# A change to a kernel

A Trainium2 kernel in raw Bass for eight cores. Each change is traced through the code before it is run; then its result is given, and at the end why.

## The inputs

From the reference program:

~~~python
D_MODEL = 1024
BATCH = 8
SEQ = 2048
DEPTH = 2
SG_WIDTH = D_MODEL // 2
SG_CHUNK = 128
SG_GROUPS = 4
CV_WIDTH = D_MODEL // 2
CV_KERNEL = 31
HEAD_DIM = 64
N_Q_HEADS = D_MODEL // 2 // HEAD_DIM
N_KV_HEADS = N_Q_HEADS // 4
Q_WIDTH = N_Q_HEADS * HEAD_DIM
KV_WIDTH = N_KV_HEADS * HEAD_DIM
WINDOW = 128
ROPE_THETA = 10000.0
SC_WIDTH = D_MODEL // 2
SC_KERNEL = 3
N_BRANCH = 4
BRANCH_WIDTH = D_MODEL // 2
D_FF = -(-8 * D_MODEL // (3 * 256)) * 256
EPS = 1e-6
_PROJ_WIDTHS = (2 * SG_WIDTH, 2 * CV_WIDTH, Q_WIDTH, KV_WIDTH, KV_WIDTH, 3 * SC_WIDTH, N_BRANCH * D_MODEL)
PROJ_WIDTH = sum(_PROJ_WIDTHS)
PROJ_SPLITS = tuple(sum(_PROJ_WIDTHS[:i + 1]) for i in range(len(_PROJ_WIDTHS) - 1))
kernel_name = "hybrid_gated_four_mixer_block"
def setup_inputs(seed: int = 0) -> dict:
    key = jax.random.key(seed)
    ks = jax.random.split(key, 24)
    f32 = jnp.float32
    nrm = lambda k, shape, scale: jax.random.normal(k, shape, f32) * scale
    gain = lambda k, shape: 1.0 + 0.02 * jax.random.normal(k, shape, f32)
    return {
        "x": nrm(ks[0], (BATCH, SEQ, D_MODEL), 1.0),
        "norm_mix": gain(ks[1], (DEPTH, D_MODEL)),
        "w_in": nrm(ks[2], (DEPTH, D_MODEL, PROJ_WIDTH), D_MODEL ** -0.5),
        "sg_ln_g": gain(ks[3], (DEPTH, SG_WIDTH)),
        "sg_ln_b": nrm(ks[4], (DEPTH, SG_WIDTH), 0.02),
        "sg_w": nrm(ks[5], (DEPTH, SG_GROUPS, SG_CHUNK, SG_CHUNK), SG_CHUNK ** -0.5),
        "sg_b": 1.0 + nrm(ks[6], (DEPTH, SG_GROUPS, SG_CHUNK), 0.1),
        "cv_w": nrm(ks[7], (DEPTH, CV_KERNEL, CV_WIDTH), CV_KERNEL ** -0.5),
        "cv_b": nrm(ks[8], (DEPTH, CV_WIDTH), 0.02),
        "cv_ln_g": gain(ks[9], (DEPTH, CV_WIDTH)),
        "cv_ln_b": nrm(ks[10], (DEPTH, CV_WIDTH), 0.02),
        "attn_sinks": nrm(ks[11], (DEPTH, N_Q_HEADS), 1.0),
        "sc_w": nrm(ks[12], (DEPTH, SC_KERNEL, SC_WIDTH), SC_KERNEL ** -0.5),
        "w_branch": nrm(ks[13], (DEPTH, N_BRANCH, BRANCH_WIDTH, D_MODEL), BRANCH_WIDTH ** -0.5),
        "w_out": nrm(ks[14], (DEPTH, D_MODEL, D_MODEL), 0.5 * D_MODEL ** -0.5),
        "norm_ffn": gain(ks[15], (DEPTH, D_MODEL)),
        "w_gate_up": nrm(ks[16], (DEPTH, D_MODEL, 2 * D_FF), D_MODEL ** -0.5),
        "w_down": nrm(ks[17], (DEPTH, D_FF, D_MODEL), D_FF ** -0.5),
        "norm_final": gain(ks[18], (D_MODEL,)),
    }
~~~

## The kernel

This version passes the check below. Parts that the changes do not touch are left out, as marked.

~~~python
import contextlib
import itertools
import numpy as np
import concourse.bass as bass
import concourse.mybir as mybir
from concourse.bass_utils import run_bass_kernel_spmd
F32 = mybir.dt.float32
BF16 = mybir.dt.bfloat16
AF = mybir.ActivationFunctionType
ALU = mybir.AluOpType
AX = mybir.AxisListType
D = 1024
S = 2048
NB = 512
HT = 1024
NL = 2
NP = 4
# ... lines 18 to 50 left out
def _host_layout(inp, layers):
# ... lines 52 to 54 left out
    for l in layers:
        wl = inp["w_in"][l][:, perm]
        slots = []
        for i, (o, g) in enumerate(zip(WIN_OFF, WIN_GROUPS)):
# ... lines 59 to 80 left out
    for i, l in enumerate(layers):
# ... lines 82 to 168 left out
        before = self.free[i]
# ... lines 170 to 174 left out
def _tap_order():
    order = sorted((k + 17 * c, c, k) for c in range(4) for k in range(31))
    return [(c, k) for _, c, k in order]
def _taps_beside(u):
    return 2 if u % 4 else 3
def _weight_plan():
# ... lines 181 to 183 left out
    for i, name in enumerate(("cf0", "sc0", "cf1", "kv")):
        plan[(0, name)] = (i, None)
    for H in range(NP):
# ... lines 187 to 189 left out
            put(0, "sc1", (0, "cf1"))
        else:
            for name, old in (("sc0", "d4"), ("kv", "d5"), ("u", "d6"), ("q", "d7")):
                put(H, name, (H - 1, old))
            put(H, "sc1", (H, "sc0"))
        for name, old in (("gv", "kv"), ("sc2", "u"), ("sc3", "q"), ("b0", "gv"), ("g0", "sc1"), ("g1", "sc2"), ("b1", "sc3"),
                          ("g2", "g0"), ("b2", "b0"), ("g3", "g1"), ("g4", "g2"), ("b3", "b1"), ("g5", "g3"), ("g6", "g4"),
                          ("bc", "b2"), ("g7", "g5"), ("gc0", "g6"), ("gc1", "g7"), ("o0", "b3"), ("o1", "gc0")):
            put(H, name, (H, old))
        if H + 1 < NP:
            put(H + 1, "cf0", (H, "bc"))
# ... lines 201 to 207 stand in the diff
            put(H, "d%d" % i, (H, "gu%d" % (i + 7)) if i < 4 else (H, "d%d" % (i - 4)))
    return plan
def _pieces(H, j):
    if H + 1 == NP and j >= 4:
        return ((0, NB), (NB, 256), (NB + 256, 256))
    return ((0, NB), (NB, NB))
def _finished(H, name):
    if name[:2] == "cf":
        return ("glu_a", H, 1 + 2 * int(name[2]), 1)
    if name[:2] == "sc":
        return ("sc_b", H, int(name[2]), 1)
# ... lines 219 to 230 left out
    if name == "bc":
# ... lines 232 to 240 left out
def _program(nc, known):
# ... lines 242 to 261 left out
    def shaped(flat, shape):
# ... lines 263 to 265 left out
        return flat.rearrange("p (%s) -> p %s" % (names, names), **{"d%d" % i: n for i, n in enumerate(shape)})
# ... lines 267 to 352 left out
    def first(H):
# ... lines 354 to 356 left out
    def lone(H, t):
        return first(H) and t < 2
# ... lines 359 to 362 left out
    FIN = ((6, 7), (4, 5), (0, 1), (2, 3))
    def pe_program():
# ... lines 365 to 376 left out
        def norm1(H, b):
            p = take(("n1", H, b), ("n1_ln", H, b))
            pe.wait_ge(*ev("n1_a", H, b))
            pe.matmul(bank(p), lhsT=onesb, rhs=SA[b], start=True, stop=False)
            pe.wait_ge(*ev("n1_sq", H, b, 7))
            pe.matmul(bank(p), lhsT=onesb, rhs=HB[hb.at(("n1", H, b, 7))], start=False, stop=True).then_inc(*done("n1_mm", H, b))
# ... lines 383 to 386 left out
        def glu(H, c, b, ready=None):
# ... lines 388 to 397 left out
        def conv(c, b, k0, k1):
            if k0 == 0:
                pe.wait_ge(*ev("glu_y", 0, c, b))
                pe.wait_ge(*ev("diag", c))
                take(("cv", c, b), ("cv_y", c, b))
            p = bank(banks.place[("cv", c, b)])
            for k in range(k0, k1):
                ins = pe.matmul(p, lhsT=diag[c][:, k, :], rhs=yglu[:, c, b * NB + k:b * NB + k + NB], start=k == 0, stop=k == 30)
            if k1 == 31:
                ins.then_inc(*done("cv_mm", c, b))
        def conv_pair(c, b):
# ... lines 409 to 414 stand in the diff
            pe.matmul(bank(p), lhsT=onesb, rhs=wtril.rearrange("p g t -> p (g t)"), start=True, stop=True).then_inc(*done("t1_mm", l))
        def short(H, c, b):
            w = weight(H, "sc%d" % c)
            if b == 0:
                pe.wait_ge(*w_ev(H, "sc%d" % c))
            p = take(("sc_c", H, c, b), ("sc_cg", H, c, b))
            dense(bank(p), w, 384, 0, xr(H, b)).then_inc(*done("sc_c", H, c, b))
            p = take(("sc_h", H, c, b), ("sc_pr", H, c, b))
            dense(bank(p), w, 384, 128, xr(H, b)).then_inc(*done("sc_h", H, c, b))
            p = take(("sc_b", H, c, b), ("sc_y", H, c, b))
            dense(bank(p), w, 384, 256, xr(H, b)).then_inc(*done("sc_b", H, c, b))
# ... lines 426 to 471 left out
        def scores(H, t):
# ... lines 473 to 475 left out
            for e in range(2):
# ... lines 477 to 480 left out
                k0 = i * 192 + (3 - nr) * 256
                kv = KA[(H + 1) % 2][hh][:, k0:k0 + nr * 256].rearrange("p (r c) -> p r c", r=nr)[:, :, 0:64]
# ... lines 483 to 493 left out
        def weighted(H, t):
# ... lines 495 to 499 left out
            for e in range(2):
# ... lines 501 to 504 left out
                for i, (v, s) in enumerate(terms):
# ... lines 506 to 509 left out
        def attend(H, s):
            if 0 <= s - 2 < 16:
                weighted(H, s - 2)
            if 0 <= s - 1 < 16:
                turns(H, s - 1)
            if s < 16:
                scores(H, s)
        def merge(H, j, b, ni):
            y, ready = ((yA, ("mix_y", H, 3, 1)), (yD, ("sc_y", H, 3, 1)), (yC, ("cl_y", H, 1, 3)))[ni]
            if b == 0 and ni == 0:
                pe.wait_ge(*w_ev(H, "g%d" % j))
            g = take(("mg_g", H, j, b, ni), ("mg_s", H, j, b, ni))
            dense(bank(g), weight(H, "g%d" % j), 384, ni * 128, xr(H, b)).then_inc(*done("mg_g", H, j, b, ni))
            if b == 0 and ni == 0 and j % 2 == 0:
                pe.wait_ge(*w_ev(H, "b%d" % (j // 2)))
            if j == 0 and b == 0:
                pe.wait_ge(*ev(*ready))
# ... lines 527 to 542 stand in the diff
            if j == 0:
                for k in range(8):
                    pe.wait_ge(*ev("ml_x", H, k, b))
            p = take(("wo", H, j, b), ("wo_x", H, j, b))
            dense(bank(p), weight(H, "o%d" % (j // 4)), 512, j % 4 * 128, lambda k: mergedT[:, k, cols(b)]).then_inc(*done("wo_mm", H, j, b))
        def norm2(H, b):
            p = take(("n2", H, b), ("n2_ln", H, b))
            pe.wait_ge(*ev("n2_a", H, b))
            pe.matmul(bank(p), lhsT=onesb, rhs=SA[b], start=True, stop=False)
            pe.wait_ge(*ev("n2_sq", H, b, 7))
            pe.matmul(bank(p), lhsT=onesb, rhs=HB[hb.at(("n2", H, b, 7))], start=False, stop=True).then_inc(*done("n2_mm", H, b))
        def up(H, f, b, ready=False):
# ... lines 555 to 574 left out
        def channel_norm(H, b):
# ... lines 576 to 586 left out
        def norm_out(H, i, n):
            p = bank(take(("ny", H, i), ("ny_ln", H, i)), (n,))
            pe.wait_ge(*ev("yp_a" if H == 2 else "ny_a", H, i))
            pe.matmul(p, lhsT=onesb, rhs=SA[i % 2][:, 0:n], start=True, stop=False)
            pe.wait_ge(*ev("ny_sq", H, i, 7))
            pe.matmul(p, lhsT=onesb, rhs=HB[hb.at(("ny", H, i, 7))][:, 0:n], start=False, stop=True).then_inc(*done("ny_mm", H, i))
        def begin():
# ... lines 594 to 599 left out
            for i, k0 in enumerate(range(0, 31, 8)):
                conv(0, 0, k0, min(k0 + 8, 31))
                if i:
                    norm1_part(1, 2 * i - 2)
                conv(1, 0, k0, min(k0 + 8, 31))
# ... lines 605 to 611 left out
            short(0, 0, 0)
            short(0, 0, 1)
            pe.wait_ge(*w_ev(0, "cf1"))
            glu(0, 2, 0)
            glu(0, 3, 0)
            table1(0)
            conv_pair(2, 0)
            glu(0, 2, 1)
            glu(0, 3, 1)
            conv_pair(2, 1)
        def mixers(H):
# ... lines 623 to 630 stand in the diff
                keys_turn(H, b)
            for i in range(8):
                gate_u(H, i)
                if i:
                    query_turn(H, i - 1)
                query(H, i)
            gate_v(H, 0)
            query_turn(H, 7)
# ... lines 639 to 646 stand in the diff
            if H == 0:
                channel_norm(H, 1)
            short(H, 2, 0)
            for g in range(2):
# ... lines 651 to 686 stand in the diff
                glu(H + 1, 0, 0, 0)
                glu(H + 1, 0, 1, 1)
                glu(H + 1, 1, 0)
                norm2(H, 1)
                glu(H + 1, 1, 1)
                pe.wait_ge(*w_ev(H + 1, "cf1"))
                for c in range(2, 4):
                    for b in range(2):
                        glu(H + 1, c, b)
                for f in range(22):
                    for b in range(2):
                        up(H, f, b, f == 0)
# ... lines 699 to 708 stand in the diff
            for j in range(8):
                for b in range(2):
                    down(H, j, b * NB, NB)
                    if j == 4 and b == 1 and H == 1:
# ... lines 713 to 720 stand in the diff
                    down(H, j, b * NB, NB)
            for c0, n in _pieces(H, 4):
                for j in range(4, 8):
                    down(H, j, c0, n)
                    if c0 == NB and j in (5, 6):
                        norm_out(H, j - 5, 256)
                    if c0 > NB and j == 6:
                        norm_out(H, 2, 256)
            norm_out(H, 3, 256)
        begin()
        for H in range(NP):
            mixers(H)
            tail(H)
            if H + 1 < NP:
# ... lines 735 to 737 left out
    def act_program():
# ... lines 739 to 759 left out
        def n1_square(H, b, k):
# ... lines 761 to 771 left out
        def n1_root(H, b):
            ac.wait_ge(*(ev("n1_mm", H, b) if H else ev("n1_s", b, 7)))
            inverse_root("n1", H, b, rs[b], bank(banks.at(("n1", H, b))), 1.0 / D)
        def n2_square(H, b, k):
            freed = ("n2_d", H, b, max(k, 1)) if k < 6 else (("n2_a", H, b) if k == 6 else ("n2_mm", H, b))
            ac.wait_ge(*ev("wo_x", H, k, b))
            s = fresh_half(("n2", H, b, k), freed)
            ac.activation(out=s, in_=xcur[:, k, cols(b)], func=AF.Square).then_inc(*done("n2_sq", H, b, k))
# ... lines 780 to 795 left out
        def short(H, c, b):
            ac.wait_ge(*ev("sc_c", H, c, b))
            cg = fresh(("sc_cg", H, c, b), ("sc_pr", H, c, b))
            ac.copy(out=cg, in_=bank(banks.at(("sc_c", H, c, b)))).then_inc(*done("sc_cg", H, c, b))
            ac.wait_ge(*ev("sc_pr", H, c, b))
            a = fresh(("sc_ac", H, c, b), ("sc_y", H, c, b))
            ac.activation(out=a, in_=pr[b][:, 2:2 + NB], func=AF.Identity,
                          scale=sm_of(H)[:, SM_SCW + c * 3 + 2:SM_SCW + c * 3 + 3]).then_inc(*done("sc_ac", H, c, b))
# ... lines 804 to 811 left out
        def values(H, b):
            if b == 0:
                ac.wait_ge(*ev("vp_0", H))
            if b == 1 and not first(H):
# ... lines 816 to 833 left out
        def channel_square(H, b, c):
            freed = ("cl_d", H, b, max(c, 1)) if c < 2 else (("cl_a", H, b) if c == 2 else ("cl_2", H, b))
            ac.wait_ge(*(ev("conv_y", H, c) if H else ev("cv_y", c, b)))
            s = fresh_half(("cl", H, b, c), freed)
            ac.activation(out=s, in_=yC[:, c, cols(b)], func=AF.Square).then_inc(*done("cl_sq", H, b, c))
        def channel_mean(H, b):
            ac.wait_ge(*ev("cl_1", H, b))
            m = fresh(("cl", H, b), ("cl_c", H, b, 3))
            ac.activation(out=m, in_=bank(banks.at(("cl_1", H, b))), func=AF.Identity, scale=1.0 / 512).then_inc(*done("cl_mean", H, b))
        def channel_root(H, b):
            ac.wait_ge(*ev("cl_var", H, b))
            inverse_root("cl", H, b, rs[b], rs[b], 1.0)
        def channel_out(H, b):
            tables(SILUS)
            for c in range(4):
                ac.wait_ge(*ev("cl_ct", H, b, c))
                ac.activation(out=yC[:, c, cols(b)], in_=FD[fd.at(("cl", H, b, c))], func=AF.Silu,
                              bias=sm_of(H)[:, SM_CVLB + c:SM_CVLB + c + 1],
                              scale=sm_of(H)[:, SM_CVG + c:SM_CVG + c + 1]).then_inc(*done("cl_y", H, b, c))
        def soft(H, t, e):
# ... lines 854 to 869 left out
        def turned(H, t):
            s0 = 2 if lone(H, t) else 0
            ac.wait_ge(*ev("att_t", H, t))
            ac.copy(out=PT[t % 4][:, s0:6, :], in_=bank(banks.at(("att_t", H, t)), (6, 128), BF16)[:, s0:6, :]).then_inc(*done("att_pt", H, t))
        def attended(H, t):
            n, hh = divmod(t, 2)
            ac.wait_ge(*ev("att_o", H, t))
            ac.copy(out=yAt[:, hh * 2:hh * 2 + 2, n * 128:(n + 1) * 128].rearrange("p g (e t) -> p e g t", e=2),
                    in_=bank(banks.at(("att_o", H, t)), (2, 2, 64))).then_inc(*done("att_y", H, t))
# ... lines 879 to 883 left out
        def merge_last(H, j, b):
            tables(EXPS, GELUS, SILUS)
            ac.wait_ge(*ev("ml_g", H, j, b))
            s = fresh(("ml", H, j, b), ("ml_m", H, j, b))
            ac.activation(out=s, in_=bank(banks.at(("ml_g", H, j, b))), func=AF.Tanh, scale=0.5).then_inc(*done("ml_s", H, j, b))
        def up(H, f, b):
            tables(SILUS)
            ac.wait_ge(*ev("up_g", H, f, b))
            s = fresh(("up", H, f, b), ("up_y", H, f, b))
            ac.activation(out=s, in_=bank(banks.at(("up_g", H, f, b))), func=AF.Silu).then_inc(*done("up_s", H, f, b))
# ... lines 894 to 904 left out
        def ny_root(H, i):
            n = NB if H == 2 else 256
            r = rs[i] if H == 2 else rs[i // 2][:, i % 2 * 256:i % 2 * 256 + 256]
            ac.wait_ge(*ev("ny_mm", H, i))
            inverse_root("ny", H, i, r, bank(banks.at(("ny", H, i)), (n,)), 1.0 / D)
        def begin():
            ac.wait_ge(*ev("ones"))
            for k in range(8):
                n1_square(0, 0, k)
            n1_root(0, 0)
            glu(0, 0, 0)
            n1_square(0, 1, 0)
            n1_square(0, 1, 1)
            glu(0, 1, 0)
            for k in range(2, 8):
                n1_square(0, 1, k)
            n1_root(0, 1)
            conv_out(0, 0)
            conv_out(1, 0)
            glu(0, 0, 1)
            glu(0, 1, 1)
            conv_out(0, 1)
            conv_out(1, 1)
            short(0, 0, 0)
            short(0, 0, 1)
            glu(0, 2, 0)
            glu(0, 3, 0)
# ... lines 932 to 945 stand in the diff
            for b in range(2):
                key(H, b)
                values(H, b)
# ... lines 949 to 1028 stand in the diff
                glu(H + 1, 0, 1)
                glu(H + 1, 1, 0)
                n2_root(H, 1)
                glu(H + 1, 1, 1)
                for c in range(2, 4):
                    for b in range(2):
                        glu(H + 1, c, b)
                order = _tap_order()
                taps = 12
                for f in range(22):
                    for b in range(2):
                        up(H, f, b)
                        for c, k in order[taps - _taps_beside(2 * f + b - 1):taps]:
                            if k == 30:
                                conv_done(H + 1, c)
# ... lines 1044 to 1054 stand in the diff
            N = H + 1
            for b in range(2):
                for c in range(3):
                    channel_square(N, b, c)
            conv_done(N, 3)
            for b in range(2):
                channel_square(N, b, 3)
            if H == 2:
                ny_square(H, 0, 0)
                ny_square(H, 1, 0)
                ny_square(H, 0, 1)
            channel_mean(N, 0)
            channel_root(N, 0)
            channel_mean(N, 1)
            channel_out(N, 0)
# ... lines 1070 to 1074 left out
            channel_root(N, 1)
            channel_out(N, 1)
# ... lines 1077 to 1080 left out
        def downs_last():
# ... lines 1082 to 1090 left out
            ny_root(H, 0)
            ny_square(H, 2, 6)
            ny_root(H, 1)
# ... lines 1094 to 1096 left out
            ny_root(H, 2)
            ny_square(H, 3, 7)
            ny_root(H, 3)
        begin()
        for H in range(NP):
            mixers(H)
            tail(H)
            if H + 1 < NP:
# ... lines 1105 to 1107 left out
    def dve_program():
# ... lines 1109 to 1142 left out
        def n1_add(H, b, k):
# ... lines 1144 to 1153 left out
        def n1_scale(H, b, k):
            if k == 0:
                ve.wait_ge(*ev("n1_rs", H, b))
            stt(XN[H % 2][:, k, cols(b)], xsrc(H, b)[:, k, :], sm_of(H)[:, SM_NMIX + k:SM_NMIX + k + 1], rs[b],
                ALU.mult, ALU.mult).then_inc(*done("n1_x", H, b, k))
        def n2_add(H, b, k):
# ... lines 1160 to 1169 left out
        def n2_scale(H, b, k):
            if k == 0:
                ve.wait_ge(*ev("n2_rs", H, b))
            stt(XN[H % 2][:, k, cols(b)], xcur[:, k, cols(b)], sm_of(H)[:, SM_NFFN + k:SM_NFFN + k + 1], rs[b],
                ALU.mult, ALU.mult).then_inc(*done("n2_x", H, b, k))
        def glu_edge(H):
            ve.wait_ge(*ev("n1_x", H, 0 if H == 0 else 1, 7))
            if first(H):
# ... lines 1178 to 1231 left out
        def short_edge(H, c, b):
# ... lines 1233 to 1236 left out
            if first(H) and b == 0:
# ... lines 1238 to 1241 left out
        def short_mul(H, c, b):
            ve.wait_ge(*ev("sc_h", H, c, b))
            ve.wait_ge(*ev("sc_cg", H, c, b))
            tt(pr[b][:, 2:2 + NB], bank(banks.at(("sc_h", H, c, b))), FA[fa.at(("sc_cg", H, c, b))], ALU.mult).then_inc(*done("sc_pr", H, c, b))
        def short_keep(H, c, b):
            ve.wait_ge(*ev("sc_pr", H, c, b))
            ve.tensor_copy(out=phist[:, c, :], in_=pr[b][:, NB:NB + 2]).then_inc(*done("sc_k", H, c, b))
        def short_taps(H, c, b):
            ac = FA[fa.at(("sc_ac", H, c, b))]
            w = SM_SCW + c * 3
            ve.wait_ge(*ev("sc_ac", H, c, b))
            stt(ac, pr[b][:, 1:1 + NB], sm_of(H)[:, w + 1:w + 2], ac, ALU.mult, ALU.add).then_inc(*done("sc_t", H, c, b))
            ve.wait_ge(*ev("sc_t", H, c, b))
            stt(ac, pr[b][:, 0:NB], sm_of(H)[:, w:w + 1], ac, ALU.mult, ALU.add).then_inc(*done("sc_u", H, c, b))
        def short_out(H, c, b):
            ve.wait_ge(*ev("sc_b", H, c, b))
            ve.wait_ge(*ev("sc_u", H, c, b))
            tt(yD[:, c, cols(b)], FA[fa.at(("sc_ac", H, c, b))], bank(banks.at(("sc_b", H, c, b))), ALU.mult).then_inc(*done("sc_y", H, c, b))
        def short(H, c, b):
            short_edge(H, c, b)
            short_mul(H, c, b)
            short_keep(H, c, b)
            short_taps(H, c, b)
            short_out(H, c, b)
# ... lines 1266 to 1335 left out
        def soft_max(H, t):
# ... lines 1337 to 1347 left out
        def soft_scale(H, t):
# ... lines 1349 to 1372 left out
        def merge_last(H, j, b):
            ve.wait_ge(*ev("ml_s", H, j, b))
            ve.wait_ge(*ev("ml_b", H, j, b))
            m = fresh(("ml", H, j, b), ("ml_x", H, j, b))
            stt(m, FA[fa.at(("ml", H, j, b))], 1.0, bank(banks.at(("ml_b", H, j, b))), ALU.add, ALU.mult).then_inc(*done("ml_m", H, j, b))
        def output(H, j, b):
            ve.wait_ge(*(ev("xd%d" % j, H) if b and j >= 4 else ev("xc%d" % j, H)))
            ve.wait_ge(*ev("wo_mm", H, j, b))
            stt(xcur[:, j, cols(b)], bank(banks.at(("wo", H, j, b))), 0.5, xcur[:, j, cols(b)], ALU.mult, ALU.add).then_inc(*done("wo_x", H, j, b))
        def up(H, f, b):
            ve.wait_ge(*ev("up_s", H, f, b))
            ve.wait_ge(*ev("up_u", H, f, b))
            tt(gT[:, f, cols(b)], bank(banks.at(("up_u", H, f, b))), FA[fa.at(("up", H, f, b))], ALU.mult).then_inc(*done("up_y", H, f, b))
        def down(H, j, c0, n=NB):
# ... lines 1387 to 1392 left out
        def channel_mean(H, b):
# ... lines 1394 to 1403 left out
        def channel_scale(H, b):
            ve.wait_ge(*ev("cl_rs", H, b))
            ve.wait_ge(*ev("cl_c", H, b, 3))
            for c in range(4):
                ct = FD[fd.at(("cl", H, b, c))]
                tt(ct, ct, rs[b], ALU.mult).then_inc(*done("cl_ct", H, b, c))
# ... lines 1410 to 1414 left out
        def ny_add(i, j):
# ... lines 1416 to 1429 left out
        def final_pair(b, js):
            for j in js:
                final(2, b, b * NB, NB, j)
        def begin():
            setup()
            diagonal(0)
            for k in range(8):
                n1_scale(0, 0, k)
# ... lines 1438 to 1442 left out
            diagonal(3)
            for k in range(8):
                n1_scale(0, 1, k)
            glu(0, 0, 1)
            glu(0, 1, 1)
            mask(0)
            short(0, 0, 0)
            short(0, 0, 1)
            glu(0, 2, 0)
            glu(0, 3, 0)
            offsets(0)
# ... lines 1454 to 1459 stand in the diff
                fill_queries(0, r)
            for r in range(2):
                fill_keys(0, r)
        def mixers(H):
            if H:
                short_edge(H, 0, 0)
                short_mul(H, 0, 0)
# ... lines 1467 to 1474 stand in the diff
                    old_values(H, 1)
                short_out(H, 0, 0)
                short_mul(H, 0, 1)
                short_keep(H, 0, 1)
# ... lines 1479 to 1484 stand in the diff
            key_a(H, 1)
            key_put(H, 0)
            key_c(H, 1)
            query_a(H, 0)
            key_put(H, 1)
            query_c(H, 0)
            for i in range(1, 8):
                query_a(H, i)
                query_put(H, i - 1)
                if i < 7:
                    query_c(H, i)
                if H == 3 and i in (1, 3, 5):
                    for b in range(2):
                        final_pair(b, FIN[(i + 1) // 2])
# ... lines 1499 to 1501 left out
            gate_scale(H, 0)
            query_put(H, 7)
            gate_stats(H, 2)
            gate_scale(H, 1)
            gate_stats(H, 3)
            gate_scale(H, 2)
            short_edge(H, 1, 0)
            short_mul(H, 1, 0)
            gate_scale(H, 3)
            short_keep(H, 1, 0)
            short_taps(H, 1, 0)
# ... lines 1513 to 1520 stand in the diff
            gate_scale(H, 5)
            gate_stats(H, 7)
            gate_scale(H, 6)
            short_mul(H, 1, 1)
            gate_scale(H, 7)
            short_keep(H, 1, 1)
# ... lines 1527 to 1534 stand in the diff
            for g in range(2):
                for b in range(2):
                    mix(H, g, b)
            short_out(H, 2, 0)
            if H == 0:
                channel_mean(H, 1)
# ... lines 1541 to 1624 stand in the diff
                conv_start()
                conv(H + 1, 2)
                glu(H + 1, 1, 0)
                conv(H + 1, 2)
                glu(H + 1, 1, 1)
                for k in range(8):
                    n2_scale(H, 1, k)
                for c, b in ((2, 0), (2, 1), (3, 0), (3, 1)):
                    glu(H + 1, c, b)
                    conv(H + 1, 2)
                keep_edge(H + 1)
                for f in range(22):
                    for b in range(2):
                        up(H, f, b)
                        conv(H + 1, _taps_beside(2 * f + b))
            else:
# ... lines 1641 to 1650 stand in the diff
            N = H + 1
            for r in range(2):
                fill_keys(N, r)
            down(H, 0, 0)
            conv(N, 3)
            down(H, 0, NB)
            if not first(N):
                old_keys(N)
            conv(N, 3)
            down(H, 1, 0)
            conv(N, 3)
# ... lines 1662 to 1675 left out
            channel_mean(N, 0)
            down(H, 5, NB)
            down(H, 6, 0)
            channel_scale(N, 0)
            channel_mean(N, 1)
            down(H, 6, NB)
            channel_scale(N, 1)
            down(H, 7, 0)
            down(H, 7, NB)
        def downs_last():
            H = 3
            for j in range(4):
# ... lines 1688 to 1691 left out
                for i in range(4):
                    ny_add(i, j)
            for j in range(4, 8):
                down(H, j, 0)
                if j < 7:
                    ny_add(0, j)
                    ny_add(1, j)
            for j in range(4, 8):
                down(H, j, NB, 256)
                if j < 7:
                    ny_add(2, j)
# ... lines 1703 to 1707 left out
            for j in range(4, 7):
                down(H, j, NB + 256, 256)
                ny_add(3, j)
# ... lines 1711 to 1719 left out
        for H in range(NP):
            mixers(H)
            tail(H)
            if H + 1 < NP:
# ... lines 1724 to 1726 left out
    def pool_program():
# ... lines 1728 to 1731 left out
        def weight_src(H, name):
# ... lines 1733 to 1742 left out
            if name == "bc":
# ... lines 1744 to 1752 left out
        def load(H, name):
            slot, old = plan[(H, name)]
            src = weight_src(H, name)
            if old is not None:
                po.wait_ge(*ev(*_finished(*old)))
            po.dma_start(out=W[slot][:, 0:src.shape[1]], in_=src).then_inc(*landed("w%d" % slot, H, name))
        def load_first():
# ... lines 1760 to 1765 left out
            load(0, "sc0")
            load(0, "cf1")
            load(0, "kv")
# ... lines 1769 to 1811 left out
        def merge_last(H, j, b):
            if j == 0 and b == 0:
                po.wait_ge(*ev("mg_x", H, 7, 1, 2))
            po.wait_ge(*ev("ml_m", H, j, b))
            tt(mergedT[:, j, cols(b)], xcur[:, j, cols(b)], FD[fd.at(("ml", H, j, b))], ALU.add).then_inc(*done("ml_x", H, j, b))
        def channel_add(H, b, c):
# ... lines 1818 to 1826 left out
        def ny_add(i, j):
# ... lines 1828 to 1832 left out
                tt(acc, HB[hb.at(("ny", H, i, 0))], s, ALU.add).then_inc(*done("yp_d", H, i, 1))
            elif j < 6:
                po.wait_ge(*ev("yp_d", H, i, j - 1))
                tt(acc, acc, s, ALU.add).then_inc(*done("yp_d", H, i, j))
            else:
                po.wait_ge(*ev("cl_2", H + 1, i))
                po.wait_ge(*ev("yp_d", H, i, j - 1))
                tt(SA[i], acc, s, ALU.add).then_inc(*done("yp_a", H, i))
        def begin():
            load_first()
            load_mask(0)
# ... lines 1844 to 1852 stand in the diff
                load(H, "sc1")
            key_sum(H, 0)
            if H == 0:
                load(H, "sc1")
            key_sum(H, 1)
# ... lines 1858 to 1865 stand in the diff
            gate_root(H, 0)
            query_sum(H, 7)
            for ti in range(1, 6):
                gate_root(H, ti)
# ... lines 1870 to 1878 stand in the diff
                    mix(H, g, b)
            load(H, "g1")
            for g in range(2, 4):
                for b in range(2):
                    mix(H, g, b)
            load(H, "b1")
            for j in range(8):
                for b in range(2):
                    merge(H, j, b, 1)
                    if b == 1:
                        load(H, ("g2", "g3", "g4", "g5", "g6", "g7", "gc0", "gc1")[j])
# ... lines 1890 to 1892 left out
                if j % 2:
                    load(H, ("b2", "b3", "bc", "o0")[j // 2])
        def tail(H):
            for j in range(4):
                for b in range(2):
                    merge_last(H, j, b)
            load(H, "o1")
            for b in range(2):
                for j in range(4, 8):
                    merge_last(H, j, b)
            if H + 1 < NP:
                load(H + 1, "cf1")
                load(H + 1, "cf0")
# ... lines 1906 to 1916 stand in the diff
        def downs(H):
            N = H + 1
            load(H, "d4")
            for c in (1, 2):
                channel_add(N, 0, c)
            load(H, "d5")
            for c in (1, 2):
                channel_add(N, 1, c)
            load(H, "d6")
            load(H, "d7")
            load(N, "sc0")
            if H == 2:
                for j in range(1, 5):
                    for b in range(2):
                        ny_add(b, j)
            load(N, "kv")
            if H == 2:
# ... lines 1934 to 1942 stand in the diff
            tail(H)
            if H + 1 < NP:
                downs(H)
            else:
                for j in range(4, 8):
                    load(H, "d%d" % j)
    def sp_program():
        sp = nc.sync
        def x_src(H):
            return x_d if lay(H) == 0 else xm_d
# ... lines 1953 to 2005 left out
        for H in range(NP):
            if H == 3:
                for js in FIN:
# ... lines 2009 to 2011 left out
            if H + 1 < NP:
                load_norm(H + 1, 0)
            load_x(H, 0, 1)
            if H + 1 < NP:
# ... lines 2016 to 2026 left out
            if H + 1 < NP:
# ... lines 2028 to 2061 left out
~~~

## The check

Each version is built for the chip and then run in the instruction-level simulator with its race detector on. The run must end, and the outputs must be finite and agree with the reference within bounds. A version can fail by a data race, a semaphore race, a deadlock, NaN or inf, wrong values, a read of memory that it has not written, or a refusal by the build. The simulator fills memory that was never written with NaN and refuses most reads of bytes that still belong to an earlier tile.

## Change 1, to the kernel above

~~~diff
--- before.py
+++ after.py
@@ -201,7 +201,7 @@
             put(H + 1, "cf1", (H, "gc1"))
             first = ((H, "o0"), (H, "o1"), (H + 1, "cf0"), (H + 1, "cf1"))
         else:
-            first = ((H, "o0"), (H, "o1"), (H, "bc"), (H, "gc1"))
+            first = ((H, "bc"), (H, "gc1"), (H, "o0"), (H, "o1"))
         for i in range(11):
             put(H, "gu%d" % i, first[i] if i < 4 else (H, "gu%d" % (i - 4)))
         for i in range(8):
@@ -409,6 +409,8 @@
             for k0 in range(0, 31, 8):
                 conv(c, b, k0, min(k0 + 8, 31))
                 conv(c + 1, b, k0, min(k0 + 8, 31))
+                if c == 2 and b == 1 and k0 == 0:
+                    channel_norm(0, 0)
         def table1(l):
             p = take(("t1", l), ("t1", l))
             pe.wait_ge(*ev("wtril", l))
@@ -527,16 +529,20 @@
             p = take(("mg_b", H, j, b, ni), ("mg_m", H, j, b, ni))
             w = weight(H, "b%d" % (j // 2))[:, j % 2 * 1536:j % 2 * 1536 + 1536]
             dense(bank(p), w, 384, ni * 128, lambda k: y[:, k, cols(b)], 4).then_inc(*done("mg_b", H, j, b, ni))
-        def merge_last(H, j, b):
+        def last_gate(H, j, b):
             if j % 4 == 0 and b == 0:
                 pe.wait_ge(*w_ev(H, "gc%d" % (j // 4)))
             g = take(("ml_g", H, j, b), ("ml_s", H, j, b))
             dense(bank(g), weight(H, "gc%d" % (j // 4)), 512, j % 4 * 128, xr(H, b)).then_inc(*done("ml_g", H, j, b))
+        def last_branch(H, j, b):
             if j == 0 and b == 0:
                 pe.wait_ge(*w_ev(H, "bc"))
                 pe.wait_ge(*ev("att_y", H, 15))
             p = take(("ml_b", H, j, b), ("ml_m", H, j, b))
             dense(bank(p), weight(H, "bc")[:, j * 512:(j + 1) * 512], 128, 0, lambda k: yAt[:, k, cols(b)], 4).then_inc(*done("ml_b", H, j, b))
+        def merge_last(H, j, b):
+            last_gate(H, j, b)
+            last_branch(H, j, b)
         def output(H, j, b):
             if j % 4 == 0 and b == 0:
                 pe.wait_ge(*w_ev(H, "o%d" % (j // 4)))
@@ -623,8 +629,10 @@
             if H:
                 short(H, 0, 0)
                 if H == 3:
+                    norm_out(2, 0, NB)
+                short(H, 0, 1)
+                if H == 3:
                     norm_out(2, 1, NB)
-                short(H, 0, 1)
             for b in range(2):
                 keys(H, b)
                 values(H, b)
@@ -639,8 +647,6 @@
             for ti in range(1, 4):
                 gate_v(H, ti)
             short(H, 1, 0)
-            if H == 0:
-                channel_norm(H, 0)
             for ti in range(4, 8):
                 gate_v(H, ti)
             short(H, 1, 1)
@@ -651,36 +657,41 @@
                 for b in range(2):
                     mix(H, g, b)
             short(H, 2, 1)
-            attend(H, 0)
             for g in range(2, 4):
                 for b in range(2):
                     mix(H, g, b)
             short(H, 3, 0)
-            attend(H, 1)
             short(H, 3, 1)
-            attend(H, 2)
+            attend(H, 0)
             for j in range(8):
                 for b in range(2):
                     for ni in range(3):
                         merge(H, j, b, ni)
-                    if 2 * j + b + 3 < 18:
-                        attend(H, 2 * j + b + 3)
+                    attend(H, 2 * j + b + 1)
         def tail(H):
-            for j in range(4):
+            last_gate(H, 0, 0)
+            last_gate(H, 0, 1)
+            attend(H, 17)
+            last_gate(H, 1, 0)
+            last_branch(H, 0, 0)
+            last_branch(H, 0, 1)
+            last_branch(H, 1, 0)
+            merge_last(H, 1, 1)
+            for j in range(2, 4):
                 for b in range(2):
                     merge_last(H, j, b)
-                    if H + 1 < NP and j == 1 and b == 0:
-                        norm1(H + 1, 0)
+                if H + 1 < NP and j == 2:
+                    norm1(H + 1, 0)
             for b in range(2):
                 for j in range(4, 8):
                     merge_last(H, j, b)
             for j in range(8):
                 output(H, j, 0)
-                if H + 1 < NP and j == 1:
+                if H + 1 < NP and j == 5:
                     norm1(H + 1, 1)
             for j in range(8):
                 output(H, j, 1)
-                if j == 3:
+                if j == (4 if H + 1 < NP else 1):
                     norm2(H, 0)
             if H + 1 < NP:
                 pe.wait_ge(*w_ev(H + 1, "cf0"))
@@ -699,10 +710,11 @@
             else:
                 up(H, 0, 0, True)
                 norm2(H, 1)
-                up(H, 1, 0)
-                up(H, 0, 1, True)
-                up(H, 1, 1)
-                for f in range(2, 22):
+                for f in range(1, 4):
+                    up(H, f, 0)
+                for f in range(4):
+                    up(H, f, 1, f == 0)
+                for f in range(4, 22):
                     for b in range(2):
                         up(H, f, b)
         def downs(H):
@@ -713,8 +725,6 @@
                         table1(1)
                     if j == 5:
                         channel_norm(H + 1, b)
-            if H == 2:
-                norm_out(2, 0, NB)
         def downs_last(H):
             for j in range(4):
                 for b in range(2):
@@ -932,14 +942,19 @@
             conv_out(2, 0)
             conv_out(3, 0)
             glu(0, 2, 1)
+            for c in range(4):
+                channel_square(0, 0, c)
             glu(0, 3, 1)
+            channel_mean(0, 0)
+            channel_root(0, 0)
+            channel_out(0, 0)
             conv_out(2, 1)
             conv_out(3, 1)
         def mixers(H):
-            if H == 3:
-                ny_root(2, 0)
             if H:
                 short(H, 0, 0)
+                if H == 3:
+                    ny_root(2, 0)
                 short(H, 0, 1)
                 if H == 3:
                     ny_root(2, 1)
@@ -949,80 +964,65 @@
             for i in range(8):
                 gate_u(H, i)
                 query(H, i)
-                if H == 0 and i in (2, 3, 4, 5):
-                    channel_square(H, 0, i - 2)
+                if H == 0 and i < 4:
+                    channel_square(H, 1, i)
             for ti in range(4):
                 gate_v(H, ti)
             short(H, 1, 0)
-            if H == 0:
-                channel_mean(H, 0)
             for ti in range(4, 8):
                 gate_v(H, ti)
-                if H == 0:
-                    channel_square(H, 1, ti - 4)
-            if H == 0:
-                channel_root(H, 0)
             short(H, 1, 1)
             if H == 0:
                 channel_mean(H, 1)
-                channel_out(H, 0)
             short(H, 2, 0)
             if H == 0:
                 channel_root(H, 1)
             short(H, 2, 1)
             if H == 0:
                 channel_out(H, 1)
-            for e in range(2):
-                soft(H, 0, e)
             short(H, 3, 0)
-            for e in range(2):
-                soft(H, 1, e)
-            turned(H, 0)
             short(H, 3, 1)
-            attended(H, 0)
-            turned(H, 1)
             for u in range(16):
                 j, b = divmod(u, 2)
-                if u + 2 < 16:
-                    soft(H, u + 2, 0)
+                soft(H, u, 0)
                 merge(H, j, b, 0)
-                if u + 2 < 16:
-                    soft(H, u + 2, 1)
-                if u == 15 and H + 1 < NP:
-                    n1_square(H + 1, 0, 3)
-                    n1_square(H + 1, 0, 4)
+                soft(H, u, 1)
                 merge(H, j, b, 1)
                 merge(H, j, b, 2)
-                if u + 1 < 16:
-                    attended(H, u + 1)
-                if u + 2 < 16:
-                    turned(H, u + 2)
-                if u >= 14 and H + 1 < NP:
-                    for k in ((0, 1, 2), (5, 6, 7))[u - 14]:
-                        n1_square(H + 1, 0, k)
+                if u:
+                    attended(H, u - 1)
+                turned(H, u)
         def tail(H):
             more = H + 1 < NP
-            order = [(0, 0), (0, 1), (1, 0), (1, 1), (2, 0), (2, 1), (3, 0), (3, 1)]
-            for j, b in order:
+            merge_last(H, 0, 0)
+            merge_last(H, 0, 1)
+            attended(H, 15)
+            for k, (j, b) in enumerate(((1, 0), (1, 1), (2, 0), (2, 1))):
                 merge_last(H, j, b)
-                if more and (j, b) == (1, 0):
-                    n1_root(H + 1, 0)
-            for j in range(4, 8):
-                merge_last(H, j, 0)
-            for j in range(4, 8):
                 if more:
-                    n1_square(H + 1, 1, 2 * j - 8)
-                    n1_square(H + 1, 1, 2 * j - 7)
-                merge_last(H, j, 1)
-            n2_square(H, 0, 0)
+                    n1_square(H + 1, 0, 2 * k)
+                    n1_square(H + 1, 0, 2 * k + 1)
+            if more:
+                n1_root(H + 1, 0)
+            merge_last(H, 3, 0)
+            merge_last(H, 3, 1)
+            for b in range(2):
+                for j in range(4, 8):
+                    merge_last(H, j, b)
+            for k in range(8):
+                if more:
+                    n1_square(H + 1, 1, k)
+                if k < 5:
+                    n2_square(H, 0, k)
             if more:
                 n1_root(H + 1, 1)
-            for j in range(1, 8):
-                n2_square(H, 0, j)
-            for j in range(3):
-                n2_square(H, 1, j)
+            for k in range(5, 8):
+                n2_square(H, 0, k)
+            if more:
+                for j in range(5):
+                    n2_square(H, 1, j)
             n2_root(H, 0)
-            for j in range(3, 8):
+            for j in range(5 if more else 0, 8):
                 n2_square(H, 1, j)
             if more:
                 glu(H + 1, 0, 0)
@@ -1044,11 +1044,10 @@
                         taps += _taps_beside(2 * f + b)
             else:
                 n2_root(H, 1)
-                up(H, 0, 0)
-                up(H, 1, 0)
-                up(H, 0, 1)
-                up(H, 1, 1)
-                for f in range(2, 22):
+                for b in range(2):
+                    for f in range(4):
+                        up(H, f, b)
+                for f in range(4, 22):
                     for b in range(2):
                         up(H, f, b)
         def downs(H):
@@ -1454,6 +1453,8 @@
             glu(0, 2, 1)
             glu(0, 3, 1)
             keep_edge(0)
+            channel_mean(0, 0)
+            channel_scale(0, 0)
             ve.wait_ge(*ev("cv_mm", 3, 1))
             ve.wait_ge(*ev("hist", 1))
             for r in range(2):
@@ -1467,8 +1468,6 @@
                 if not first(H):
                     old_values(H, 0)
                 short_keep(H, 0, 0)
-                if H == 3:
-                    final_pair(0, FIN[0])
                 short_edge(H, 0, 1)
                 short_taps(H, 0, 0)
                 if not first(H):
@@ -1479,6 +1478,7 @@
                 short_taps(H, 0, 1)
                 short_out(H, 0, 1)
                 if H == 3:
+                    final_pair(0, FIN[0])
                     final_pair(1, FIN[0])
             key_a(H, 0)
             key_c(H, 0)
@@ -1513,8 +1513,6 @@
             short_out(H, 1, 0)
             short_edge(H, 1, 1)
             gate_stats(H, 4)
-            if H == 0:
-                channel_mean(H, 0)
             gate_stats(H, 5)
             gate_scale(H, 4)
             gate_stats(H, 6)
@@ -1527,8 +1525,6 @@
             short_taps(H, 1, 1)
             short_out(H, 1, 1)
             short_edge(H, 2, 0)
-            if H == 0:
-                channel_scale(H, 0)
             short_mul(H, 2, 0)
             short_keep(H, 2, 0)
             short_taps(H, 2, 0)
@@ -1541,84 +1537,60 @@
             short(H, 2, 1)
             if H == 0:
                 channel_scale(H, 1)
-            soft_max(H, 0)
             for g in range(2, 4):
                 for b in range(2):
                     mix(H, g, b)
-            short_edge(H, 3, 0)
-            short_mul(H, 3, 0)
-            soft_scale(H, 0)
-            short_keep(H, 3, 0)
-            short_taps(H, 3, 0)
-            short_out(H, 3, 0)
-            soft_max(H, 1)
-            short_edge(H, 3, 1)
-            short_mul(H, 3, 1)
-            soft_scale(H, 1)
-            short_keep(H, 3, 1)
-            short_taps(H, 3, 1)
-            short_out(H, 3, 1)
-            soft_max(H, 2)
+            short(H, 3, 0)
+            short(H, 3, 1)
             for u in range(16):
                 j, b = divmod(u, 2)
+                soft_max(H, u)
                 merge(H, j, b, 0)
-                if u + 2 < 16:
-                    soft_scale(H, u + 2)
-                if u == 15 and H + 1 < NP:
-                    for k in range(1, 4):
-                        n1_add(H + 1, 0, k)
+                soft_scale(H, u)
                 merge(H, j, b, 1)
-                if u == 15 and H + 1 < NP:
-                    n1_add(H + 1, 0, 4)
                 merge(H, j, b, 2)
-                if u + 3 < 16:
-                    soft_max(H, u + 3)
-            if H + 1 < NP:
-                for k in range(5, 7):
-                    n1_add(H + 1, 0, k)
         def tail(H):
             more = H + 1 < NP
             merge_last(H, 0, 0)
             merge_last(H, 0, 1)
-            merge_last(H, 1, 0)
-            for i, (j, b) in enumerate(((1, 1), (2, 0), (2, 1), (3, 0), (3, 1))):
-                if more:
-                    for k in ((0, 1), (2, 3), (4, 5), (6, 7), ())[i]:
-                        n1_scale(H + 1, 0, k)
+            for k, (j, b) in enumerate(((1, 0), (1, 1), (2, 0), (2, 1))):
                 merge_last(H, j, b)
-            for j in range(4, 8):
-                merge_last(H, j, 0)
-            for i, j in enumerate(range(4, 8)):
-                merge_last(H, j, 1)
-                if more:
-                    for k in ((1, 2), (3, 4), (5, 6), ())[i]:
-                        n1_add(H + 1, 1, k)
-            output(H, 0, 0)
-            output(H, 1, 0)
-            n2_add(H, 0, 1)
-            for j in range(2, 8):
-                if more:
-                    n1_scale(H + 1, 1, j - 2)
+                if more and k:
+                    n1_add(H + 1, 0, 2 * k - 1)
+                    n1_add(H + 1, 0, 2 * k)
+            merge_last(H, 3, 0)
+            if more:
+                for k in range(8):
+                    n1_scale(H + 1, 0, k)
+            merge_last(H, 3, 1)
+            for b in range(2):
+                for j in range(4, 8):
+                    merge_last(H, j, b)
+            for j in range(8):
+                if more and 1 <= j < 7:
+                    n1_add(H + 1, 1, j)
                 output(H, j, 0)
-                if j < 7:
+                if 1 <= j < 7 and not more:
                     n2_add(H, 0, j)
             if more:
-                n1_scale(H + 1, 1, 6)
-                n1_scale(H + 1, 1, 7)
+                for k in range(8):
+                    n1_scale(H + 1, 1, k)
+                    output(H, k, 1)
+                    if 1 <= k < 7:
+                        n2_add(H, 0, k)
                 glu_edge(H + 1)
-            output(H, 0, 1)
-            output(H, 1, 1)
-            n2_add(H, 1, 1)
-            output(H, 2, 1)
-            n2_add(H, 1, 2)
-            output(H, 3, 1)
-            n2_add(H, 1, 3)
-            for j in range(4, 8):
-                output(H, j, 1)
-                n2_scale(H, 0, 2 * j - 8)
-                n2_scale(H, 0, 2 * j - 7)
-                if j < 7:
-                    n2_add(H, 1, j)
+                for k in range(1, 7):
+                    n2_add(H, 1, k)
+                for k in range(8):
+                    n2_scale(H, 0, k)
+            else:
+                output(H, 0, 1)
+                for k in range(8):
+                    n2_scale(H, 0, k)
+                    if k < 7:
+                        output(H, k + 1, 1)
+                for k in range(1, 7):
+                    n2_add(H, 1, k)
             if more:
                 glu(H + 1, 0, 0)
                 glu(H + 1, 0, 1)
@@ -1641,10 +1613,12 @@
                 up(H, 0, 0)
                 for k in range(8):
                     n2_scale(H, 1, k)
-                up(H, 1, 0)
-                up(H, 0, 1)
-                up(H, 1, 1)
-                for f in range(2, 22):
+                    if k % 4 == 3:
+                        up(H, 1 + k // 4, 0)
+                up(H, 3, 0)
+                for f in range(4):
+                    up(H, f, 1)
+                for f in range(4, 22):
                     for b in range(2):
                         up(H, f, b)
         def downs(H):
@@ -1844,9 +1818,14 @@
             load(0, "u")
             clear_values(0)
             load(0, "q")
+            channel_add(0, 0, 1)
+            channel_add(0, 0, 2)
         def mixers(H):
             if H:
                 load(H, "q")
+                if H == 3:
+                    for b in range(2):
+                        ny_add(b, 6)
                 clear_values(H)
                 if not first(H):
                     old_values(H)
@@ -1858,8 +1837,8 @@
             load(H, "gv")
             for i in range(6):
                 query_sum(H, i)
-                if H == 0 and i in (4, 5):
-                    channel_add(H, 0, i - 3)
+                if H == 0 and i in (1, 3):
+                    channel_add(H, 1, i // 2 + 1)
             load(H, "sc2")
             query_sum(H, 6)
             load(H, "sc3")
@@ -1870,9 +1849,6 @@
             for ti in range(6, 8):
                 gate_root(H, ti)
             load(H, "b0")
-            if H == 0:
-                channel_add(H, 1, 1)
-                channel_add(H, 1, 2)
             load(H, "g0")
             for g in range(2):
                 for b in range(2):
@@ -1906,11 +1882,7 @@
                 for i in range(11):
                     load(H, "gu%d" % i)
             else:
-                load(H, "gu3")
-                load(H, "gu2")
-                load(H, "gu0")
-                load(H, "gu1")
-                for i in range(4, 11):
+                for i in (1, 0) + tuple(range(2, 11)):
                     load(H, "gu%d" % i)
             for i in range(4):
                 load(H, "d%d" % i)
@@ -1934,9 +1906,6 @@
                 for b in range(2):
                     ny_add(b, 5)
             load(N, "u")
-            if H == 2:
-                for b in range(2):
-                    ny_add(b, 6)
         begin()
         for H in range(NP):
             mixers(H)
~~~

### Trace

1. The hunks, in the diff's order.
   - Weight plan: at H=3, gu0..gu3 take the slots of bc, gc1, o0, o1.
   - PE `conv_pair`: `channel_norm(0, 0)` enters between conv chunks. It leaves PE `mixers`.
   - PE `merge_last` is split into `last_gate` and `last_branch`.
   - PE `mixers`: `norm_out(2, 0, NB)` arrives from `downs`. `attend` runs two steps later, up to 16 in the loop, and 17 moves into `tail`.
   - PE `tail`: `norm1(H+1, 0)` now follows j=2 and `norm1(H+1, 1)` follows output j=5. `norm2(H, 0)` follows output (j,1) with j=4 for H<3 and j=1 for H=3.
   - PE last half: the first four `up` columns run b-major.
   - ACT: the same moves of channel norm, soft, turned, attended, squares and roots.
   - DVE: the same moves. `n2_add(H, 0, k)` goes from the `output(H, j, 0)` loop to the `output(H, k, 1)` loop when `more`.
   - Pool: `channel_add(0, ...)`, `ny_add(b, 6)` and the order of the gu loads.

2. Weight plan. Do loads and slots agree? gu1 comes from gc1 and gu0 from bc. The Pool order `(1, 0) + tuple(range(2, 11))` loads gu1 (the last gate finishes first), gu0, gu2 (o0), gu3 (o1). Each `load` waits `_finished(*old)`. gu4 takes gu0's slot, and the `up` columns f=0..3 need only gu0 and gu1, both loaded earlier. No cycle appears here.

3. `channel_norm(0, 0)` inside `conv_pair(2, 1)`, after the k0=0 chunks. Can its inputs be ready? ACT issues `conv_out(2, 0)`, `conv_out(3, 0)`, `glu(0, 2, 1)`, then the four squares. None of these needs the end of conv (2,1). Pool's two adds follow `load(0, "q")`, and DVE's mean and scale follow `keep_edge(0)`. `conv_out(2, 1)` on ACT comes later. The norm's body is among the left-out lines; the order shown closes it as far as it can be read.

4. Attention shift. For u=0, PE has `attend(H, 0)` (scores 0) before the loop, and ACT `soft(H, 0, ·)` follows. After unit 0, `attend(1)` does turns 0 and scores 1; ACT `turned(H, 0)` comes after its unit-0 merges. For u=7, `attend(8)` does weighted 6, turns 7, scores 8, matching ACT `attended(6)` then `turned(7)`. For u=15, `attend(16)` does weighted 14 and turns 15. In `tail`, `attend(H, 17)` does weighted 15 after two gates; ACT runs two `merge_last`, then `attended(H, 15)`. PE then issues gate (1,0) and reaches `pe.wait_ge(*ev("att_y", H, 15))`. ACT needs the two gates and weighted 15, all already issued. This closes.

5. `norm1(H + 1, 0)` after PE j=2. It waits `n1_a`, whose last add is k=6. DVE adds 1,2 after merge (1,1), 3,4 after (2,0), 5,6 after (2,1). PE has issued both halves of j=2 by then. ACT's squares 6 and 7 follow merge (2,1). No circular wait.

6. `norm1(H + 1, 1)` after PE output (5,0). The DVE loop runs `n1_add(H + 1, 1, j)` before `output(H, j, 0)`, so add 6 needs output (5,0) behind it and not (6,0). ACT before square 6 issues n2 squares up to k=4, which need `wo_x` of (4,0). The fit is exact, and it holds.

7. `norm2(H, 0)` for H=0, where `more` is true. What produces its operand? PE does:
   - output (0,1), (1,1), (2,1), (3,1), (4,1);
   - then `norm2(H, 0)`, whose wait `pe.wait_ge(*ev("n2_a", H, b))` stands before `rhs=SA[b]`;
   - then output (5,1), (6,1), (7,1).

   The body of DVE `n2_add` is left out. The printed ACT line fixes which add signals `n2_a`: `freed = ("n2_d", H, b, max(k, 1)) if k < 6 else (("n2_a", H, b) if k == 6 else ...)`. The buffer of square 6 is released by `n2_a`, so `n2_a` is the add that consumes square 6. Square 7 goes to PE separately through `rhs=HB[hb.at(("n2", H, b, 7))]`. Therefore `n2_a` for b=0 comes from `n2_add(H, 0, 6)`.

8. Where DVE now issues that add. With `more`, the `output(H, j, 0)` loop skips it: `if 1 <= j < 7 and not more`. The only call is in `for k in range(8): n1_scale(H + 1, 1, k); output(H, k, 1); if 1 <= k < 7: n2_add(H, 0, k)`. By hand:
   - k=1: output (1,1), add 1.
   - k=4: output (4,1), add 4.
   - k=5: output (5,1) holds `ve.wait_ge(*ev("wo_mm", H, j, b))` for j=5, b=1.
   - k=6: output (6,1), then add 6.

   `wo_mm` (5,1) is incremented by the matmul in PE `output(H, 5, 1)`, which stands behind `norm2(H, 0)` in PE's stream.

9. Does another path break the circle? PE waits for add 6; add 6 stands behind DVE output (5,1); that waits for PE output (5,1), behind PE's own wait. The Trainium skill says VectorE's queue is strict FIFO and that on PE only LDWEIGHTS is pulled ahead, with matmuls in program order; neither engine can step past its wait. The printed Pool `tail` has no n2 add. Bank choice does not matter. In the version before, the adds stood in the b=0 output loop, so PE's place after j=3 was safe; the change moved both, and the new place is too early by two output columns. The circle closes in the first `tail`, H=0.

10. H=3 for comparison. `not more` keeps the adds in the b=0 loop and PE does `norm2` after j=1, so add 6 does not depend on b=1 outputs. That branch is sound in this respect. The reordered `up` calls agree on PE, ACT and DVE: (0,0), (1..3,0), (0..3,1), then f=4 on.

11. ACT's HB ring in `tail`: up to n2 square 4 of b=0 is written before `n1_root(H + 1, 1)`, while its release waits for DVE adds after `n1_scale`. The number of HB slots is left out, so this stays an open, lesser doubt of the same kind.

12. `norm_out(2, 0, NB)` in `mixers(3)`: Pool's `ny_add(b, 6)` comes after `load(H, "q")`, and ACT `ny_root(2, 0)` after `short(H, 0, 0)`, matching PE. Nothing circular shows.

13. Weighing. The circle of steps 7 to 9 is certain on every schedule and is reached at H=0, before any output is complete. The forecast is that PE and DVE wait on each other for ever at `n2_a` and `wo_mm` (5,1).

Verdict before the run: it deadlocks (chance of passing: 4 in 100).

### Result

The version deadlocked.

~~~text
DeadlockException: Deadlock detected!
simulate(): machine quiescent with 5 timeline(s) still parked — deadlock:
  Core 0: ACT waits for DVE, DVE waits for ACT.
  Core 0: ACT is stuck at I-14962 (EventSemaphore, just before kernel.py:781): s_sum (Sem202) is 7 and must be >= 11. DVE I-18769 (TensorTensor, kernel.py:1118) would add 1, but comes 2 instructions after I-18767, where DVE is stuck; 82 more instructions would add to it.
  Core 0: DVE is stuck at I-18767 (EventSemaphore, just before kernel.py:1118): s_square (Sem101) is 38 and must be >= 39. ACT I-14963 (Activation, kernel.py:781) would add 1, but comes 1 instruction after I-14962, where ACT is stuck; 169 more instructions would add to it.
  Core 0: PE is stuck at I-2483 (EventSemaphore, just before kernel.py:380): s_n1_a (Sem167) is 1 and must be >= 2. DVE I-18787 (TensorTensor, kernel.py:1118) would add 1, but comes 20 instructions after I-18767, where DVE is stuck; 4 more instructions would add to it.
  Core 0: SP is stuck at I-24782 (EventSemaphore, just before kernel.py:1965): s_dn_x (Sem180) is 0 and must be >= 2. DVE I-19268 (TensorTensor, kernel.py:1118) would add 1, but comes 501 instructions after I-18767, where DVE is stuck; 67 more instructions would add to it.
  Core 0: PL is stuck at I-23813 (EventSemaphore, just before kernel.py:1732): s_wo_mm (Sem170) is 6 and must be >= 12. PE I-2495 (Matmult, kernel.py:373) would add 1, but comes 12 instructions after I-2483, where PE is stuck; 57 more instructions would add to it.
~~~

## Trying a fix

ACT holds square 38 and DVE wants 39. Squares before this point: 16 norm, 8 channel, 8 of `n1_square(1, 0, k)`, then three pairs; the 39th is `n1_square(1, 1, 3)`. `s_sum` 7 is five adds of (1, 0) and two of (1, 1). The awaited 11 comes after adds 3 to 5 and is `n2_add(0, 0, 1)`, which DVE issues later. The added ACT loop alternates n1 and n2 squares, so step 11's doubt is the fault; likely HB has five slots. Placing the n1 squares first keeps DVE's two sums apart. PE waits at `norm1(1, 1)`, Pool at `s_wo_mm` 6. Steps 7 to 9 found a second circle: `norm2(H, 0)` must follow output (6,1), because `n2_add(H, 0, 6)` does.

~~~diff
--- before.py
+++ after.py
@@ -692,5 +692,5 @@
             for j in range(8):
                 output(H, j, 1)
-                if j == (4 if H + 1 < NP else 1):
+                if j == (6 if H + 1 < NP else 1):
                     norm2(H, 0)
             if H + 1 < NP:
@@ -1013,6 +1013,6 @@
                 if more:
                     n1_square(H + 1, 1, k)
-                if k < 5:
-                    n2_square(H, 0, k)
+            for k in range(5):
+                n2_square(H, 0, k)
             if more:
                 n1_root(H + 1, 1)
~~~

With five slots, n1 squares reuse slots freed by n1 adds, and n2 squares 0 to 4 need only n1 adds 3 to 5, `n1_a` and `n1_mm`, all before the root. Later squares follow DVE's n2 adds. PE's outputs through (6,1) let DVE reach add 6 before `norm2`. The H=3 order is unchanged. The left-out bodies, bank reuse and the moved final norm, none yet reached in the run, remain the risk; passing is more likely than not. Chance of passing: 72 in 100.

The patched version passed the check.

The run bears out that the two edits together cure both circles; the patched version was not run on a chip. Neither edit was tested alone, and five HB slots remain a guess. Given up are the alternation of squares and two columns of `norm2`'s early place. "need only" is false: each n2 square also waits for `wo_x`. "none yet reached" is false of left-out bodies and of bank reuse: DVE's n1 adds had run, and PE had taken far more than eight banks.

## Why change 1 failed

The deciding rule combines the code's slot release with the Trainium skill's strict FIFO for ScalarE and VectorE. Before the change ACT issued every n1 square ahead of the n2 squares. The second rule: PE may wait for a sum only after the outputs ahead of its last add in DVE's stream; adds in the b=0 loop secured that. The waits are real semaphore waits, so a chip would hang too (not run).

The trace in hindsight. The outcome came by another circle; step 11 held the reported one as an open doubt but wrongly called it lesser, and the result settles it. Step 6, "The fit is exact, and it holds": PE is parked exactly there. Step 13, "certain on every schedule and is reached at H=0": it was not reached, since no b=1 output was issued. Its "PE and DVE wait on each other" is false of this run: the message pairs ACT with DVE. The circle of steps 7 to 9 follows from the printed order but was not run; the patched version lacks it, since `norm2(H, 0)` there follows output (6,1). Steps 3, 7 and 11 rested on left-out bodies or the ring depth.

To carry over. When producers of two sums are interleaved through one ring of buffers, follow each slot's release to its consumer's place in the other engine's stream, and count how many slots stay held before that consumer can run.
